# A change to a kernel

A Trainium2 kernel in raw Bass. Each change is traced through the code before it is run; then its result is given, and at the end why.

## The inputs

From the reference program:

~~~python
D_MODEL = 1024
BATCH = 1
SEQ = 256
DEPTH = 1
GDN_HEADS = 8
GDN_DK = 64
GDN_DV = 64
GDN_CONV = 4
GDN_CHUNK = 64
NSA_HEADS = 8
NSA_KV_GROUPS = 2
NSA_HPG = NSA_HEADS // NSA_KV_GROUPS
NSA_DH = 64
NSA_BRANCHES = 3
CMP_BLOCK = 32
CMP_STRIDE = 16
SEL_BLOCK = 64
N_SELECT = 16
WINDOW = 512
NSA_QBLOCK = 64
FORCE_BONUS = 1e4
REL_BUCKETS = 32
REL_MAX_DIST = 128
PEER_HEADS = 8
PEER_NKEYS = 128
PEER_N_EXPERTS = PEER_NKEYS * PEER_NKEYS
PEER_TOPK = 16
PEER_DQ = 256
PEER_DQH = PEER_DQ // 2
PEER_TOKBLOCK = 128
GDN_QKV_W = 2 * GDN_HEADS * GDN_DK + GDN_HEADS * GDN_DV
GDN_Z_W = GDN_HEADS * GDN_DV
GDN_BETA_W = GDN_HEADS
GDN_DECAY_W = GDN_HEADS
NSA_Q_W = NSA_HEADS * NSA_DH
NSA_KV_W = NSA_BRANCHES * 2 * NSA_KV_GROUPS * NSA_DH
NSA_GATE_W = NSA_HEADS * NSA_BRANCHES
MERGE_W = 2 * D_MODEL
N_IN = GDN_QKV_W + GDN_Z_W + GDN_BETA_W + GDN_DECAY_W + NSA_Q_W + NSA_KV_W + NSA_GATE_W + MERGE_W
RMS_EPS = 1e-6
NEG = -1e30
kernel_name = 'hybrid_gdn_nsa_peer_block'
def setup_inputs(seed: int = 0) -> dict:
    key = jax.random.key(seed)
    ks = jax.random.split(key, 24)
    f32 = jnp.float32
    def nrm(k, shape, sc):
        return jax.random.normal(k, shape, f32) * sc
    L = DEPTH
    dt = jnp.exp(jax.random.uniform(ks[5], (L, GDN_HEADS), f32, math.log(1e-3), math.log(1e-1)))
    return {
        'x': nrm(ks[0], (BATCH, SEQ, D_MODEL), 1.0),
        'rel_bias': nrm(ks[1], (REL_BUCKETS, NSA_HEADS), 0.5),
        'norm_final': 1.0 + nrm(ks[2], (D_MODEL,), 0.1),
        'norm_mix': 1.0 + nrm(ks[3], (L, D_MODEL), 0.1),
        'w_in': nrm(ks[4], (L, D_MODEL, N_IN), D_MODEL ** -0.5),
        'conv_w': nrm(ks[6], (L, GDN_CONV, GDN_QKV_W), GDN_CONV ** -0.5),
        'a_log': jnp.log(jax.random.uniform(ks[7], (L, GDN_HEADS), f32, 1.0, 16.0)),
        'dt_bias': dt + jnp.log(-jnp.expm1(-dt)),
        'gdn_norm': 1.0 + nrm(ks[8], (L, GDN_DV), 0.1),
        'cmp_pe_k': nrm(ks[9], (L, CMP_BLOCK, NSA_DH), 0.5),
        'cmp_pe_v': nrm(ks[10], (L, CMP_BLOCK, NSA_DH), 0.5),
        'cmp_w_k': nrm(ks[11], (L, CMP_BLOCK, NSA_DH, NSA_DH), (CMP_BLOCK * NSA_DH) ** -0.5),
        'cmp_w_v': nrm(ks[12], (L, CMP_BLOCK, NSA_DH, NSA_DH), (CMP_BLOCK * NSA_DH) ** -0.5),
        'w_branch_a': nrm(ks[13], (L, GDN_HEADS * GDN_DV, D_MODEL), (GDN_HEADS * GDN_DV) ** -0.5),
        'w_branch_b': nrm(ks[14], (L, NSA_HEADS * NSA_DH, D_MODEL), (NSA_HEADS * NSA_DH) ** -0.5),
        'w_out': nrm(ks[15], (L, D_MODEL, D_MODEL), D_MODEL ** -0.5),
        'norm_ffn': 1.0 + nrm(ks[16], (L, D_MODEL), 0.1),
        'w_query': nrm(ks[17], (L, D_MODEL, PEER_HEADS * PEER_DQ), D_MODEL ** -0.5),
        'sub_keys': nrm(ks[18], (L, PEER_HEADS, 2, PEER_NKEYS, PEER_DQH), PEER_DQH ** -0.5),
        'expert_u': nrm(ks[19], (L, PEER_N_EXPERTS, D_MODEL), D_MODEL ** -0.5),
        'expert_v': nrm(ks[20], (L, PEER_N_EXPERTS, D_MODEL), 0.5),
    }
def setup_inputs(seed=0):
    import zlib
    import numpy as np
    out = dict(_drawn_inputs(seed))
    spreads = {}
    factors = {}
    for name, (base, spread) in spreads.items():
        noise = np.random.default_rng([zlib.crc32(name.encode()), seed]).standard_normal(out[name].shape)
        drawn = base * np.exp(spread * noise) if base else spread * noise
        out[name] = __import__('jax').numpy.asarray(drawn.astype(out[name].dtype))
    for name, factor in factors.items():
        out[name] = (out[name] * factor).astype(out[name].dtype)
    return out
~~~

## The kernel

This version passes the check below. Parts that the changes do not touch are left out, as marked.

~~~python
from contextlib import ExitStack
import concourse.bass as bass
from concourse import mybir
P = 128
T = 256
TT_ = T // P
D = 1024
KT = D // P
H = 8
# ... lines 10 to 16 stand in the diff
EPS = 1e-6
NEG = -1e30
N_GDN, N_TOK, N_NSA, N_MERGE, N_CMP, N_AB, N_OUT, N_WQ, N_SK = 12, 8, 8, 16, 4, 8, 8, 16, 2
T_GDN = 0
T_TOK = T_GDN + N_GDN
T_NSA = T_TOK + N_TOK
T_MERGE = T_NSA + N_NSA
T_CMP = T_MERGE + N_MERGE
T_AB = T_CMP + N_CMP
T_OUT = T_AB + N_AB
T_WQ = T_OUT + N_OUT
T_SK = T_WQ + N_WQ
# ... lines 29 to 34 stand in the diff
C_FLIP = C_CMASK + 32
N_CONST = C_FLIP + 128
R_NM, R_NF, R_CW, R_PE, R_ALOG, R_DT, R_GN = 0, 8, 16, 64, 128, 136, 144
# ... lines 38 to 43 stand in the diff
AX = mybir.AxisListType
def build(nc, x, stream, consts, params, onehot, relb, nfinal, bias_scratch, out, debug=None):
    ctx = ExitStack()
    with ctx:
        def sb(name, shape, dt=F32):
            return ctx.enter_context(nc.sbuf_tensor(name, shape, dt))
        semaphores = {}
        def sem(name):
            if name not in semaphores:
                semaphores[name] = ctx.enter_context(nc.semaphore(name))
            return semaphores[name]
        ring = sb("ring", [P, NSLOT, 1024])
        xr = sb("xr", [P, TT_, D])
# ... lines 57 to 63 stand in the diff
        ident = cst[:, C_ID:C_ID + P]
        tri = cst[:, C_TRI:C_TRI + P]
        same = cst[:, C_SAME:C_SAME + P]
        ones = cst[:, C_ONES:C_ONES + P]
        iota = cst[:, C_IOTA:C_IOTA + P]
# ... lines 69 to 71 left out
        hT = at(0, 2048).rearrange("p (k t) -> p k t", k=KT)
# ... lines 73 to 94 left out
        nwT = at(25472, 1024).rearrange("p (i q t) -> p i q t", i=TT_, q=HP)
        AT = at(27520, 2048).rearrange("p (i h t) -> p i h t", i=TT_, h=H)
# ... lines 97 to 117 stand in the diff
        act_w = at(0, NKEYS * T).rearrange("p (e t) -> p e t", e=NKEYS)
        qT = at(16384, 4096).rearrange("p (n t) -> p n t", n=16)
# ... lines 120 to 126 left out
        cand2 = at(28544, 256)
        topv = at(28800, 256).rearrange("p (i h k) -> p i h k", i=TT_, h=H)
# ... lines 129 to 142 stand in the diff
        rms = sm(0, 8)
        sg = sm(8, 64).rearrange("p (i c) -> p i c", i=TT_)
        ga_ = sm(72, 16).rearrange("p (i h) -> p i h", i=TT_)
# ... lines 146 to 163 left out
        cmx = sm(496, 16).rearrange("p (i h) -> p i h", i=TT_)
        gs = sm(512, 16).rearrange("p (i h) -> p i h", i=TT_)
        gr = sm(528, 16).rearrange("p (i h) -> p i h", i=TT_)
# ... lines 167 to 173 stand in the diff
            return ps[:, b, a:a + n]
        def slot(n):
            return ring[:, n % NSLOT, :]
        def each(ap, n):
            return ap.unsqueeze(2).broadcast_to([ap.shape[0], ap.shape[1], n])
# ... lines 179 to 182 left out
        def _(sp):
            sp.dma_start(xr[:, :, :], x.rearrange("(i p) d -> p i d", p=P)).then_inc(sem("x_in"), 16)
            sp.dma_start(cst[:, :], consts).then_inc(sem("consts_in"), 16)
# ... lines 186 to 201 stand in the diff
        @block.tensor
        def _(pe):
            def mm(o, lhsT, rhs, start=True, stop=True):
                return pe.matmul(o, lhsT, rhs, start=start, stop=stop, skip_group_check=True)
            def arrived(n):
                pe.wait_ge(sem(f"slot{n % NSLOT}_in"), 16 * (n // NSLOT + 1))
            pe.wait_ge(sem("onehot_in"), 32)
            mm(bank(0, 0, N_E1)[0:H], rel[0:33, :], E[0:33, 0:N_E1]).then_inc(sem("bias_row_done"), 1)
# ... lines 210 to 214 left out
            m.then_inc(sem("bias_cmp_done"), 1)
            pe.wait_ge(sem("consts_in"), 16)
            for i in range(TT_):
                pe.wait_ge(sem("xn_ready"), i + 1)
                for half in range(2):
                    for j in range(4):
# ... lines 221 to 235 stand in the diff
            for k in range(N_TOK):
                arrived(T_TOK + k)
                w = slot(T_TOK + k)
# ... lines 239 to 242 left out
                m.then_inc(sem("tiles_used"), 1)
            for n in range(N_NSA):
                project(N_GDN + n, T_NSA + n)
            for f in range(6):
                part, i = f // 2, f % 2
                pe.wait_ge(sem("silu_done"), 4 * (part + 1))
# ... lines 249 to 262 left out
            for i in range(TT_):
                pe.wait_ge(sem("grhs_ready"), i + 1)
                for half in range(2):
                    if i == 1 and half == 1:
                        pe.wait_ge(sem("gcl_evac"), 1)
# ... lines 268 to 307 left out
                    m.then_inc(sem("tiles_used"), 1)
# ... lines 309 to 374 left out
            for lv in range(1, N_LEV):
# ... lines 376 to 381 left out
                for g in range(4):
# ... lines 383 to 386 left out
                    b0 = 4 + 2 * (g % 2)
# ... lines 388 to 441 left out
            for j in range(N_AB):
# ... lines 443 to 450 left out
                m.then_inc(sem("tiles_used"), 1)
            for k in range(N_OUT):
# ... lines 453 to 458 left out
                m.then_inc(sem("tiles_used"), 1)
            pe.wait_ge(sem("mix_ready"), N_AB)
            for i in range(TT_):
                pe.wait_ge(sem("xn2_ready"), i + 1)
                for half in range(2):
                    for j in range(4):
# ... lines 465 to 479 stand in the diff
                pe.wait_ge(sem("q_evac"), 8 * s + 8)
                for i in range(TT_):
                    for half in range(2):
# ... lines 483 to 485 left out
                        for j in range(4):
                            n = half * 4 + j
# ... lines 488 to 535 stand in the diff
                    for j in range(4):
                        k = half * 4 + j
                        m = pe.transpose(bank(2 * i + half, j * P, P), peerT[:, k, i * P:(i + 1) * P], ident)
                    m.then_inc(sem("peer_done"), 1)
        @block.scalar
# ... lines 541 to 562 stand in the diff
                   .then_inc(sem("tt_evac"), 1)
            act.wait_ge(sem("tok_evac"), TT_)
            act.activation(sg, tk[:, :, 0:32], ACT.Sigmoid).then_inc(sem("sg_ready"), 1)
            for n in range(N_MERGE):
# ... lines 567 to 572 stand in the diff
                    act.activation(ea, par_cols(R_ALOG, 8), ACT.Exp).then_inc(sem("ge_out"), 1)
                    act.wait_ge(sem("ssq_ready"), 1)
                    act.activation(rq, ssq, ACT.Sqrt).then_inc(sem("rq_root"), 1)
            act.wait_ge(sem("gcl_evac"), 1)
# ... lines 577 to 589 left out
            for f in range(8):
                act.wait_ge(sem("fT_done"), f + 1)
                act.activation(XT[:, f // 2, f % 2], bank(f % 4), ACT.Copy).then_inc(sem("fT_evac"), 1)
            for i in range(TT_):
                act.wait_ge(sem("pc_in"), i + 1)
                act.activation(pc[:, i], pc[:, i], ACT.Exp).then_inc(sem("pc_exp"), 1)
            for b in range(4):
                act.wait_ge(sem("BT_done"), b + 1)
                act.activation(BT[:, 2 * b:2 * b + 2, :], bank(b), ACT.Copy).then_inc(sem("BT_in"), 1)
            for i in range(TT_):
                act.wait_ge(sem("pcT_done"), i + 1)
                act.activation(pcT[:, i, :], bank(i, 0, P), ACT.Copy).then_inc(sem("pcT_evac"), 1)
# ... lines 602 to 617 left out
            for g in range(4):
                act.wait_ge(sem("T0_done"), g + 1)
                act.activation(Tm[:, g], bank(g), ACT.Copy).then_inc(sem("T_ready"), 1)
            for n in range(4 * (N_LEV - 1)):
# ... lines 622 to 624 left out
                act.activation(Yb[:, n % 4], bank(n % 4), ACT.Copy).then_inc(sem("Y_evac"), 1)
            for i in range(TT_):
                act.wait_ge(sem("nwT_done"), i + 1)
                act.activation(nwT[:, i], bank(i), ACT.Copy).then_inc(sem("nwT_evac"), 1)
            for c in range(T // CH):
                rows = slice(CH * (c % 2), CH * (c % 2) + CH)
                act.wait_ge(sem("o_done"), c + 1)
                act.activation(oa[rows, c // 2, :], ps[rows, 3, :], ACT.Copy).then_inc(sem("o_evac"), 1)
            act.wait_ge(sem("oss_ready"), 1)
            act.activation(osr, oss, ACT.Sqrt).then_inc(sem("osr_root"), 1)
            for i in range(TT_):
                act.wait_ge(sem("obT_done"), i + 1)
                act.activation(obT[:, :, i * P:(i + 1) * P], bank(i), ACT.Copy).then_inc(sem("obT_evac"), 1)
# ... lines 638 to 648 stand in the diff
                    tile_done(T_SK + s)
                else:
                    act.wait_ge(sem("key_sc_done"), 3 * s + f % 4 + 1)
                act.activation(sc[:, i, 8 * s + 4 * half:8 * s + 4 * half + 4, :], bank(4 + f % 4), ACT.Copy)\
                   .then_inc(sem("key_sc_evac"), 1)
# ... lines 654 to 676 stand in the diff
            act.wait_ge(sem("rms_mean"), 3)
            act.activation(rms[:, 4:6], rms[:, 2:4], ACT.Sqrt).then_inc(sem("rms_root"), 1)
        @block.vector
        def _(dve):
# ... lines 681 to 685 left out
            tt, ts, stt = dve.tensor_tensor, dve.tensor_scalar, dve.scalar_tensor_tensor
            def tile_done(n):
                dve.wait_ge(sem("tiles_used"), n + 1)
            def rms_scale(turn):
# ... lines 690 to 692 left out
                ts(rms[:, 2:4], rms[:, 0:2], 1.0 / D, EPS, ALU.mult, ALU.add).then_inc(sem("rms_mean"), 1)
                dve.wait_ge(sem("rms_root"), turn)
                link(dve.reciprocal(rms[:, 6:8], rms[:, 4:6]))
            dve.wait_ge(sem("bias_row_done"), 1)
            dve.tensor_copy(rrs[0:H, :], bank(0, 0, N_E1)[0:H]).then_inc(sem("bias_read"), 1)
            dve.wait_ge(sem("bias_cmp_done"), 1)
            for i in range(TT_):
                src = bank(1, i * NCMP * H, NCMP * H).rearrange("p (n h) -> p h n", h=H)
                dve.tensor_copy(bcmp[:, i, :, 0:NCMP], src).then_inc(sem("bias_read"), 1)
            dve.wait_ge(sem("x_in"), 16)
            rms_scale(1)
            for i in range(TT_):
                ts(junk[:, i, :], xr[:, i, :], rms[:, 6 + i:7 + i], None, ALU.mult).then_inc(sem("xn_ready"), 1)
            dve.wait_ge(sem("params_in"), 16)
            for f in range(4):
                i, half = f // 2, f % 2
# ... lines 709 to 714 stand in the diff
                link(ts(conv[:, n, :], pad[:, n, 0:T], par[:, c0:c0 + 1], None, ALU.mult))
                for j in range(1, 4):
                    m = stt(out=conv[:, n, :], in0=pad[:, n, j:j + T], scalar=par[:, c0 + j:c0 + j + 1],
# ... lines 718 to 728 left out
            for s in range(2):
                dve.wait_ge(sem("proj_evac"), N_GDN + (8 if s else 5))
                src = nsaf[:, 7 if s else 4, :].rearrange("p (m b) -> p b m", b=16)
                for a in range(2):
                    tt(kcpe[:, s, 16 * a:16 * a + 16, :], src[:, :, a:a + NCMP],
                       each(par_cols(R_PE + 32 * s + 16 * a, 16), NCMP), ALU.add).then_inc(sem("kcpe_ready"), 1)
# ... lines 735 to 738 left out
            ts(ssq, ssq, EPS, None, ALU.add).then_inc(sem("ssq_ready"), 1)
# ... lines 740 to 772 left out
            dve.tensor_copy(gcl, bank(4, 0, 32).rearrange("p (i c) -> p i c", i=TT_)).then_inc(sem("gcl_evac"), 1)
            dve.wait_ge(sem("gcl_evac"), 1)
            tt(ekd, gcl[:, :, 8:16], gcl[:, :, 0:8], ALU.subtract).then_inc(sem("ekd_in"), 1)
# ... lines 776 to 778 left out
            for i in range(TT_):
                tt(qd[:, i], qn[:, i], each(eg[:, i, :], DH), ALU.mult).then_inc(sem("gdn_rows_ready"), 1)
# ... lines 781 to 800 left out
            for g in range(2):
                rows = slice(DH * g, DH * g + DH)
                tile_done(T_CMP + 1)
                dve.tensor_copy(kcmpT[rows, 0:NCMP], ps[rows, g, 0:NCMP]).then_inc(sem("kvcmp_evac"), 1)
# ... lines 805 to 811 stand in the diff
                    link(stt(out=pc[:, i, 4 * g:4 * g + 4, 0:NCMP],
# ... lines 813 to 817 left out
            for i in range(TT_):
                dve.wait_ge(sem("pc_exp"), i + 1)
                link(dve.tensor_reduce(sums[:, i, :, 0], pc[:, i, :, 0:NCMP], AX.X, ALU.add))
                tt(pc[:, i], pc[:, i], over(cmask[:, i, :], H), ALU.mult).then_inc(sem("pc_ready"), 1)
            def branch_gates(i, b0, b1):
                gates = sg[:, i, 8:32].rearrange("p (h b) -> p h b", h=H)
                link(dve.reciprocal(coef[:, i, :, b0:b1], sums[:, i, :, b0:b1]))
                link(tt(coef[:, i, :, b0:b1], coef[:, i, :, b0:b1], gates[:, :, b0:b1], ALU.mult))
            for i in range(TT_):
                branch_gates(i, 0, 1)
                dve.wait_ge(sem("oc_done"), i + 1)
                tt(onsa[:, i, :].rearrange("p (h d) -> p h d", h=H), bank(2 + i).rearrange("p (h d) -> p h d", h=H),
                   each(coef[:, i, :, 0], DH), ALU.mult).then_inc(sem("oc_evac"), 1)
            dve.wait_ge(sem("BT_in"), 4)
            for n in range(TT_ * H):
# ... lines 833 to 838 left out
                stt(out=s, in0=bank(n % 2, 0, 2 * nk).rearrange("p (b j) -> p b j", b=2), scalar=DH ** -0.5,
                    in1=over(BT[:, h, T - nk:T], 2), op0=ALU.mult, op1=ALU.add).then_inc(sem("s_evac"), 1)
# ... lines 841 to 852 left out
            for n in range(4 * (N_LEV - 1)):
                g = n % 4
                b0 = 4 + 2 * (g % 2)
# ... lines 856 to 878 left out
            dve.wait_ge(sem("o_evac"), T // CH)
# ... lines 880 to 884 left out
            ts(oss, oss, 1.0 / DH, EPS, ALU.mult, ALU.add).then_inc(sem("oss_ready"), 1)
# ... lines 886 to 903 left out
            for i in range(TT_):
                ts(junk[:, i, :], xr[:, i, :], rms[:, 6 + i:7 + i], None, ALU.mult).then_inc(sem("xn2_ready"), 1)
            for f in range(4):
# ... lines 907 to 913 stand in the diff
                link(dve.match_replace(left, val[:, 0:8], src, -3e38))
# ... lines 915 to 937 left out
            for i in range(TT_):
                tt(gate[:, i], topv[:, i], each(topv[:, i, :, 0], TOPK), ALU.subtract).then_inc(sem("gate_in"), 1)
            dve.wait_ge(sem("gate_exp"), TT_)
            gsum = gs
            link(dve.tensor_reduce(gsum, gate, AX.X, ALU.add))
# ... lines 943 to 963 stand in the diff
                    xh = xr[:, i, 512 * half:512 * half + 512]
                    link(tt(xh, xh, bank(2 * i + half), ALU.add))
            rms_scale(3)
            dve.wait_ge(sem("nfinal_in"), 16)
            for i in range(TT_):
                stt(out=xr[:, i, :], in0=xr[:, i, :], scalar=rms[:, 6 + i:7 + i], in1=nfin, op0=ALU.mult,
# ... lines 970 to 982 stand in the diff
                    m = pool.tensor_scalar(grhs[:, i, h, :], tri, gg[:, i, h:h + 1], None, ALU.mult)
                m.then_inc(sem("grhs_ready"), 1)
            pool.wait_ge(sem("bias_row_out"), 16)
# ... lines 986 to 993 stand in the diff
                    .then_inc(sem("vcbd_in"), 16)
            pool.wait_ge(sem("am_evac"), 4)
            for g in range(4):
# ... lines 997 to 1000 left out
                pool.tensor_tensor(TT[:, g], over(ident, HP), TT[:, g], ALU.subtract).then_inc(sem("TT0_ready"), 1)
            pool.wait_ge(sem("gbc_done"), TT_)
            for lv in range(1, N_LEV):
                for g in range(4):
# ... lines 1005 to 1007 left out
                    pool.tensor_tensor(AbT[:, g], AT[:, i, p:H:2, :], over(level[:, lv, :], HP), ALU.mult)\
                        .then_inc(sem("AbT_ready"), 1)
# ... lines 1010 to 1029 stand in the diff
    k = np.arange(P)[:, None]
    i = np.arange(P)[None, :]
# ... lines 1032 to 1056 left out
def _layout(a):
    import numpy as np
    w_in = a["w_in"][0]
    stream = np.zeros((N_TILES, P, 1024), np.float32)
# ... lines 1061 to 1064 left out
    z0, b0, d0, q0, kv0, g0, m0 = 1536, 2048, 2056, 2064, 2576, 3344, 3368
# ... lines 1066 to 1113 left out
~~~

## The check

Each version is built for the chip and then run in the instruction-level simulator with its race detector on. The run must end, and the outputs must be finite and agree with the reference within bounds. A version can fail by a data race, a semaphore race, a deadlock, NaN or inf, wrong values, a read of memory that it has not written, or a refusal by the build. The simulator fills memory that was never written with NaN and refuses most reads of bytes that still belong to an earlier tile. The race detector takes semaphore waits and drains, with what follows from them, as order. Queue order serves between TensorE's matmuls and transposes, except in the row-tile case below; on another engine it does not order a compute instruction's write after an earlier compute instruction's read, whatever the distance. It also counts as data races, when nothing orders them, two engines on one PSUM bank and 32-partition quadrant, reads included; two matmuls from different row tiles of one tiling mode into one bank and quadrant; and two Pool instructions in which different Q7 cores both read or both write the same 16 partitions, the cores being counted from each operand's start partition. A wait on an engine's compute instruction covers its earlier compute instructions. Most reads of SBUF or PSUM bytes last written under another tensor's name are refused, padding included.

## Change 1, to the kernel above

~~~diff
--- before.py
+++ after.py
@@ -10,7 +10,7 @@
 HP = H // 2
 DH = 64
 CH = 64
-NSLOT = 8
+NSLOT = 4
 NKEYS = 128
 TOPK = 16
 NCMP = (T - 32) // 16 + 1
@@ -29,6 +29,12 @@
 T_U = T_SK + N_SK
 T_V = T_U + NKEYS
 N_TILES = T_V + NKEYS
+GROUP = 8
+HALF = NKEYS // 2
+SPLIT = ([T_GDN + n for n in range(N_GDN)] + [T_NSA + n for n in range(N_NSA)]
+         + [T_MERGE + n for n in range(N_MERGE)] + [T_WQ + n for n in range(N_WQ)])
+M_U = len(SPLIT)
+SPLIT = SPLIT + list(range(T_U, N_TILES))
 C_ID, C_TRI, C_SAME, C_ONES, C_IOTA, C_LEV = 0, 128, 256, 384, 512, 640
 N_LEV = 6
 C_CMASK = C_LEV + N_LEV * 128
@@ -38,6 +44,7 @@
 N_PAR = 208
 N_E1, N_E2 = 384, 511
 F32 = mybir.dt.float32
+F32R = mybir.dt.float32r
 U32 = mybir.dt.uint32
 ALU = mybir.AluOpType
 ACT = mybir.ActivationFunctionType
@@ -57,7 +64,10 @@
         cst = sb("cst", [P, N_CONST])
         par = sb("par", [P, N_PAR])
         small = sb("small", [P, 640])
-        arena = sb("arena", [P, 40208])
+        arena = sb("arena", [P, 35200])
+        wsplit = sb("wsplit", [P, 2, 2, 1024], F32R)
+        hsplit = sb("hsplit", [P, 2, KT, T], F32R)
+        asplit = sb("asplit", [P, 2, 2, T], F32R)
         ps = ctx.enter_context(nc.psum_tensor("ps", [P, 8, 512], F32))
         def at(off, n):
             return arena[:, off:off + n]
@@ -97,21 +107,21 @@
         mixT = at(27520, 2048).rearrange("p (k t) -> p k t", k=KT)
         attnT = at(29568, 2048).rearrange("p (i h t) -> p i h t", i=TT_, h=H)
         TT = at(31616, 2048).rearrange("p (g h j) -> p g h j", g=4, h=HP)
-        AbT = at(33664, 2048).rearrange("p (g h j) -> p g h j", g=4, h=HP)
-        grhs = at(33664, 2048).rearrange("p (i h t) -> p i h t", i=TT_, h=H)
-        kd = at(35712, 1024).rearrange("p (i h d) -> p i h d", i=TT_, h=H)
-        kd_f = at(35712, 1024).rearrange("p (i c) -> p i c", i=TT_)
-        Sb = at(36736, 1024).rearrange("p (b j) -> p b j", b=2)
-        PT = at(37760, 1024).rearrange("p (b j) -> p b j", b=2)
-        vcbd = at(38784, 512)
-        kcmpT = at(39296, 16)
-        vcs = at(39312, 128)
-        bcmp = at(39440, 256).rearrange("p (i h n) -> p i h n", i=TT_, h=H)
-        pc = at(39696, 256).rearrange("p (i h n) -> p i h n", i=TT_, h=H)
-        pc_f = at(39696, 256).rearrange("p (i c) -> p i c", i=TT_)
-        pcT = at(39952, 256).rearrange("p (i t) -> p i t", i=TT_)
-        rrs = at(36736, 384)
-        E = at(33664, N_E1 + N_E2)
+        AbT = at(4096, 2048).rearrange("p (g h j) -> p g h j", g=4, h=HP)
+        grhs = at(27520, 2048).rearrange("p (i h t) -> p i h t", i=TT_, h=H)
+        kd = at(33664, 1024).rearrange("p (i h d) -> p i h d", i=TT_, h=H)
+        kd_f = at(33664, 1024).rearrange("p (i c) -> p i c", i=TT_)
+        Sb = at(3072, 1024).rearrange("p (b j) -> p b j", b=2)
+        PT = at(26496, 1024).rearrange("p (b j) -> p b j", b=2)
+        vcbd = at(10496, 512)
+        kcmpT = at(11008, 16)
+        vcs = at(11024, 128)
+        bcmp = at(34688, 256).rearrange("p (i h n) -> p i h n", i=TT_, h=H)
+        pc = at(34944, 256).rearrange("p (i h n) -> p i h n", i=TT_, h=H)
+        pc_f = at(34944, 256).rearrange("p (i c) -> p i c", i=TT_)
+        pcT = at(11152, 256).rearrange("p (i t) -> p i t", i=TT_)
+        rrs = at(32600, 384)
+        E = at(25472, N_E1 + N_E2)
         kcpe = at(31616, 960).rearrange("p (s l n) -> p s l n", s=2, l=32)
         junk = at(27520, 2048).rearrange("p (i c) -> p i c", i=TT_)
         sq = at(29568, 2048).rearrange("p (i c) -> p i c", i=TT_)
@@ -129,14 +139,14 @@
         topi_u = at(29056, 256).bitcast(U32).rearrange("p (i h k) -> p i h k", i=TT_, h=H)
         ab_u = at(29312, 512).bitcast(U32).rearrange("p (s i c) -> p s i c", s=2, i=TT_)
         ab_f = at(29824, 512).rearrange("p (s i c) -> p s i c", s=2, i=TT_)
-        e_f = at(37632, 512).rearrange("p (s i c) -> p s i c", s=2, i=TT_)
-        gate = at(38144, 256).rearrange("p (i h k) -> p i h k", i=TT_, h=H)
-        gate_f = at(38144, 256).rearrange("p (i c) -> p i c", i=TT_)
-        h2T = at(32768, 2048).rearrange("p (k t) -> p k t", k=KT)
-        egT = at(34816, 768).rearrange("p (s t) -> p s t", s=3)
-        ohA = at(35584, 2048).rearrange("p (t j) -> p t j", t=16)
-        ohB = at(37632, 2048).rearrange("p (t j) -> p t j", t=16)
-        nfin = at(32768, 1024)
+        e_f = at(33536, 512).rearrange("p (s i c) -> p s i c", s=2, i=TT_)
+        gate = at(34048, 256).rearrange("p (i h k) -> p i h k", i=TT_, h=H)
+        gate_f = at(34048, 256).rearrange("p (i c) -> p i c", i=TT_)
+        h2T = at(0, 2048).rearrange("p (k t) -> p k t", k=KT)
+        egT = at(32768, 768).rearrange("p (s t) -> p s t", s=3)
+        ohA = at(33536, 1024).rearrange("p (t j) -> p t j", t=8)
+        ohB = at(34560, 512).rearrange("p (t j) -> p t j", t=8)
+        nfin = at(33536, 1024)
         peerT = at(0, 2048).rearrange("p (k t) -> p k t", k=KT)
         def sm(off, n):
             return small[:, off:off + n]
@@ -167,7 +177,6 @@
         oss = sm(544, 16).rearrange("p (i h) -> p i h", i=TT_)
         osr = sm(560, 16).rearrange("p (i h) -> p i h", i=TT_)
         rel = sm(576, 8)
-        k2s = sm(584, 16)
         def par_cols(off, n):
             return par[:, off:off + n]
         def bank(b, a=0, n=512):
@@ -186,16 +195,21 @@
             sp.dma_start(par[:, :], params).then_inc(sem("params_in"), 16)
             sp.dma_start(E[0:33, :], onehot).then_inc(sem("onehot_in"), 16)
             sp.dma_start(rel[0:33, :], relb).then_inc(sem("onehot_in"), 16)
-            for s in range(NSLOT):
-                sp.dma_start(slot(s), stream[s]).then_inc(sem(f"slot{s}_in"), 16)
-            def refill(group, s):
-                sp.wait_ge(sem("tiles_used"), group * NSLOT + (s - NSLOT + 1))
-                sp.dma_start(slot(s), stream[group * NSLOT + s]).then_inc(sem(f"slot{s}_in"), 16)
-            with sp.Fori(1, N_TILES // NSLOT, 1) as group:
+            def load(n):
+                sp.dma_start(slot(n), stream[n]).then_inc(sem(f"slot{n % NSLOT}_in"), 16)
+            for n in range(T_U + NSLOT):
+                if n >= NSLOT:
+                    old = n - NSLOT
+                    if old in SPLIT:
+                        sp.wait_ge(sem("lo_ready"), 2 * SPLIT.index(old) + 2)
+                    else:
+                        sp.wait_ge(sem("tiles_used"), old + 1)
+                load(n)
+            with sp.Fori(0, (N_TILES - T_U) // NSLOT - 1, 1) as turn:
                 for s in range(NSLOT):
-                    refill(group, s)
-            for s in range(N_TILES % NSLOT):
-                refill(N_TILES // NSLOT, s)
+                    n = T_U + NSLOT + s
+                    sp.wait_ge(sem("lo_ready"), turn * (2 * NSLOT) + 2 * (M_U + s + 1))
+                    sp.dma_start(slot(n), stream[turn * NSLOT + n]).then_inc(sem(f"slot{n % NSLOT}_in"), 16)
             sp.wait_ge(sem("out_ready"), TT_)
             sp.dma_start(out.rearrange("(i p) d -> p i d", p=P), xr[:, :, :]).then_inc(sem("stored"), 16)
             sp.wait_ge(sem("stored"), 16)
@@ -221,15 +235,20 @@
                         k = half * 4 + j
                         m = pe.transpose(bank(4 + 2 * i + half, j * P, P), junk[:, i, k * P:(k + 1) * P], ident)
                     m.then_inc(sem("hT_done"), 1)
+            def by_h(b, ms, past=0):
+                for half in range(2):
+                    pe.wait_ge(sem("lo_ready"), past * 2 + (2 * ms + half + 1))
+                    ks = range(4 * half, 4 * half + 4)
+                    for a, c in ((0, 0), (1, 0), (0, 1)):
+                        for k in ks:
+                            m = mm(bank(b, 0, T), wsplit[:, ms % 2, a, k * P:(k + 1) * P], hsplit[:, c, k, :],
+                                   start=(half == 0 and a == 0 and c == 0 and k == 0), stop=(half == 1 and c == 1 and k == KT - 1))
+                    m.then_inc(sem("tiles_used" if half else "half_used"), 1)
             def project(n, tile):
-                arrived(tile)
                 if n >= 4:
                     pe.wait_ge(sem("proj_evac"), n - 3)
-                w = slot(tile).rearrange("p (k m) -> p k m", k=KT)
-                for k in range(KT):
-                    m = mm(bank(n % 4, 0, T), w[:, k, :], hT[:, k, :], start=(k == 0), stop=(k == KT - 1))
-                m.then_inc(sem("tiles_used"), 1)
-            pe.wait_ge(sem("hT_ready"), 4)
+                by_h(n % 4, SPLIT.index(tile))
+            pe.wait_ge(sem("hT_split"), 4)
             pe.wait_ge(sem("bias_read"), 3)
             for n in range(N_GDN):
                 project(n, T_GDN + n)
@@ -465,15 +484,11 @@
                         k = half * 4 + j
                         m = pe.transpose(bank(2 * i + half, j * P, P), junk[:, i, k * P:(k + 1) * P], ident)
                     m.then_inc(sem("h2T_done"), 1)
-            pe.wait_ge(sem("h2T_ready"), 4)
+            pe.wait_ge(sem("hT_split"), 8)
             for n in range(N_WQ):
-                arrived(T_WQ + n)
                 if n >= 4:
                     pe.wait_ge(sem("q_evac"), n - 3)
-                w = slot(T_WQ + n).rearrange("p (k m) -> p k m", k=KT)
-                for k in range(KT):
-                    m = mm(bank(n % 4, 0, T), w[:, k, :], h2T[:, k, :], start=(k == 0), stop=(k == KT - 1))
-                m.then_inc(sem("tiles_used"), 1)
+                by_h(n % 4, SPLIT.index(T_WQ + n))
             for s in range(N_SK):
                 arrived(T_SK + s)
                 w = slot(T_SK + s).rearrange("p (n k) -> p n k", n=8)
@@ -488,48 +503,55 @@
                             m = mm(bank(4 + f % 4, j * P, P), qT[:, s * 8 + n, i * P:(i + 1) * P], w[:, n, :],
                                    start=(j == 0))
                         m.then_inc(sem("tiles_used" if f % 4 == 3 else "key_sc_done"), 1)
-            def expert_in(group, s):
-                n = T_U + s
-                pe.wait_ge(sem(f"slot{n % NSLOT}_in"), group * 16 + 16 * (n // NSLOT + 1))
-                pe.wait_ge(sem("u_evac"), group * NSLOT + (s + 1))
-                w = slot(n).rearrange("p (k m) -> p k m", k=KT)
-                for k in range(KT):
-                    m = mm(bank(s % 4, 0, T), w[:, k, :], h2T[:, k, :], start=(k == 0), stop=(k == KT - 1))
-                m.then_inc(sem("tiles_used"), 1)
-            with pe.Fori(0, NKEYS // NSLOT, 1) as group:
-                for s in range(NSLOT):
-                    expert_in(group, s)
+            groups = HALF // GROUP
+            def activations(group, s):
+                pe.wait_ge(sem("u_evac"), group * GROUP + (s + 1))
+                by_h(s % 4, M_U + s, group * GROUP)
+            def gates(turn, group, s, b0):
+                n = turn * HALF + s
+                pe.wait_ge(sem("oh_ready"), group * GROUP + (n + 1))
+                pe.wait_ge(sem("weighed"), group * GROUP + (n + 1))
+                for j in range(4):
+                    t = 4 * (s % 2) + j
+                    m = mm(bank(b0 + s % 2, j * HALF, HALF), ohA[:, t, :], ohB[:, t, :], start=(j == 0))
+                m.then_inc(sem("G_done"), 1)
+            def outputs(group, s, first=False):
+                ms = M_U + NKEYS + s
+                pe.wait_ge(sem("a_lo_ready"), group * GROUP + (s + 1))
+                for half in range(2):
+                    pe.wait_ge(sem("lo_ready"), group * (2 * GROUP) + (2 * ms + half + 1))
+                    for c in range(4 * half, 4 * half + 4):
+                        for a, b in ((0, 0), (1, 0), (0, 1)):
+                            m = mm(bank(4 + c // 2, (c % 2) * T, T), wsplit[:, ms % 2, a, c * P:(c + 1) * P],
+                                   asplit[:, s % 2, b, :],
+                                   start=(first and s == 0 and c % 2 == 0 and a == 0 and b == 0), stop=False)
+                    m.then_inc(sem("tiles_used" if half else "half_used"), 1)
+            with pe.Fori(0, groups, 1) as group:
+                for s in range(GROUP):
+                    activations(group, s)
             pe.wait_ge(sem("choice_ready"), 1)
             for s in range(3):
                 for i in range(TT_):
                     src = gate_f[:, i, :] if s == 2 else e_f[:, s, i, :]
                     m = pe.transpose(bank(4 + s, i * P, P), src, ident)
             m.then_inc(sem("egT_done"), 1)
+            pe.wait_ge(sem("egT_read"), 1)
+            with pe.Fori(0, groups, 1) as group:
+                for s in range(GROUP):
+                    gates(0, group, s, 4)
+                    activations(group + groups, s)
             pe.wait_ge(sem("u_evac"), NKEYS + 4)
-            pe.sem_inc(sem("G_done"), 4)
-            with pe.Fori(0, T // 16, 1) as group:
-                for q in range(4):
-                    pe.wait_ge(sem("ohA_ready"), group * 4 + (q + 1))
-                    pe.wait_ge(sem("ohB_ready"), group * 2 + (q // 2 + 1))
-                    pe.wait_ge(sem("weighed"), group * 4 + (q + 1))
-                    for j in range(4):
-                        t = 4 * q + j
-                        m = mm(bank(q, j * P, P), ohA[:, t, :], ohB[:, t, :], start=(j == 0))
-                    m.then_inc(sem("G_done"), 1)
-            pe.wait_ge(sem("egT_read"), 1)
-            pe.wait_ge(sem("weighed"), T // 4 + 4)
-            def expert_out(group, s, first):
-                n = T_V + s
-                pe.wait_ge(sem(f"slot{n % NSLOT}_in"), group * 16 + 16 * (n // NSLOT + 1))
-                for c in range(KT):
-                    m = mm(bank(4 + c // 2, (c % 2) * T, T), slot(n)[:, c * P:(c + 1) * P],
-                           act_w[:, group * NSLOT + s, :], start=(first and s == 0 and c % 2 == 0), stop=False)
-                m.then_inc(sem("tiles_used"), 1)
-            for s in range(NSLOT):
-                expert_out(0, s, True)
-            with pe.Fori(1, NKEYS // NSLOT, 1) as group:
-                for s in range(NSLOT):
-                    expert_out(group, s, False)
+            pe.wait_ge(sem("weighed"), HALF + 2)
+            for s in range(GROUP):
+                gates(1, 0, s, 0)
+                outputs(0, s, first=True)
+            with pe.Fori(1, groups, 1) as group:
+                for s in range(GROUP):
+                    gates(1, group, s, 0)
+                    outputs(group, s)
+            with pe.Fori(groups, 2 * groups, 1) as group:
+                for s in range(GROUP):
+                    outputs(group, s)
             pe.wait_ge(sem("peerT_ready"), 4)
             for i in range(TT_):
                 for half in range(2):
@@ -541,22 +563,49 @@
         def _(act):
             def tile_done(n):
                 act.wait_ge(sem("tiles_used"), n + 1)
+            def split(ms, past=0):
+                n = SPLIT[ms]
+                for half in range(2):
+                    cols = slice(512 * half, 512 * half + 512)
+                    act.wait_ge(sem(f"slot{n % NSLOT}_in"), past * (16 // NSLOT) + 16 * (n // NSLOT + 1))
+                    if ms >= 2:
+                        if half == 0:
+                            act.wait_ge(sem("half_used"), past + (ms - 1))
+                        else:
+                            act.wait_ge(sem("tiles_used"), past + (SPLIT[ms - 2] + 1))
+                    act.activation(wsplit[:, ms % 2, 0, cols], slot(n)[:, cols], ACT.Copy)\
+                       .then_inc(sem("hi_ready"), 1)
+            def split_h(turn):
+                for f in range(4):
+                    i, half = f // 2, f % 2
+                    act.wait_ge(sem("hT_ready"), 4 * turn + f + 1)
+                    part = slice(4 * half, 4 * half + 4), slice(i * P, (i + 1) * P)
+                    act.activation(hsplit[:, 0, part[0], part[1]], hT[:, part[0], part[1]], ACT.Copy)\
+                       .then_inc(sem("hT_hi"), 1)
+            split(0)
             act.wait_ge(sem("rms_mean"), 1)
             act.activation(rms[:, 4:6], rms[:, 2:4], ACT.Sqrt).then_inc(sem("rms_root"), 1)
+            split(1)
+            split_h(0)
             act.wait_ge(sem("pad_zero"), 1)
             for n in range(N_GDN + 2):
                 if n < N_GDN:
                     tile_done(T_GDN + n)
                     act.activation(pad[:, n, 3:259], bank(n % 4, 0, T), ACT.Copy).then_inc(sem("proj_evac"), 1)
+                    if n + 2 < N_GDN:
+                        split(n + 2)
                 if n >= 2:
                     act.wait_ge(sem("conv_done"), n - 1)
                     act.activation(conv[:, n - 2, :], conv[:, n - 2, :], ACT.Silu).then_inc(sem("silu_done"), 1)
+            split(N_GDN)
+            split(N_GDN + 1)
             tile_done(T_TOK + N_TOK - 1)
             for i in range(TT_):
                 act.activation(zs[:, i, :], bank(4 + 2 * i), ACT.Silu).then_inc(sem("z_evac"), 1)
             for n in range(N_NSA):
                 tile_done(T_NSA + n)
                 act.activation(nsaf[:, n, :], bank((N_GDN + n) % 4, 0, T), ACT.Copy).then_inc(sem("proj_evac"), 1)
+                split(N_GDN + n + 2)
             for f in range(6):
                 act.wait_ge(sem("tt_done"), f + 1)
                 act.activation(qkvt[:, f % 2, 512 * (f // 2):][:, 0:512], bank(4 + f % 4), ACT.Copy)\
@@ -567,6 +616,8 @@
                 tile_done(T_MERGE + n)
                 act.activation(mg[:, n, :], bank((N_GDN + N_NSA + n) % 4, 0, T), ACT.Sigmoid)\
                    .then_inc(sem("proj_evac"), 1)
+                if n + 2 < N_MERGE:
+                    split(N_GDN + N_NSA + n + 2)
                 if n == 3:
                     act.wait_ge(sem("ge_in"), 1)
                     act.activation(ge, ge, ACT.Exp).then_inc(sem("ge_out"), 1)
@@ -638,11 +689,15 @@
             for i in range(TT_):
                 act.wait_ge(sem("oaT_done"), i + 1)
                 act.activation(oaT[:, :, i * P:(i + 1) * P], bank(5 + i), ACT.Copy).then_inc(sem("oaT_evac"), 1)
+            split(N_GDN + N_NSA + N_MERGE)
+            split(N_GDN + N_NSA + N_MERGE + 1)
             act.wait_ge(sem("rms_mean"), 2)
             act.activation(rms[:, 4:6], rms[:, 2:4], ACT.Sqrt).then_inc(sem("rms_root"), 1)
+            split_h(1)
             for n in range(N_WQ):
                 tile_done(T_WQ + n)
                 act.activation(qT[:, n, :], bank(n % 4, 0, T), ACT.Copy).then_inc(sem("q_evac"), 1)
+                split(N_GDN + N_NSA + N_MERGE + n + 2)
             for f in range(8):
                 s, i, half = f // 4, (f // 2) % 2, f % 2
                 if f % 4 == 3:
@@ -654,23 +709,45 @@
             act.wait_ge(sem("q_evac"), N_WQ)
             act.sem_inc(sem("u_evac"), 4)
             act.preload_act_table(ACT.Gelu_apprx_tanh)
+            groups = HALF // GROUP
             def gelu(group, s):
-                act.wait_ge(sem("tiles_used"), group * NSLOT + (T_U + s + 1))
-                act.activation(act_w[:, group * NSLOT + s, :], bank(s % 4, 0, T), ACT.Gelu_apprx_tanh)\
+                act.wait_ge(sem("tiles_used"), group * GROUP + (T_U + s + 1))
+                act.activation(act_w[:, group * GROUP + s, :], bank(s % 4, 0, T), ACT.Gelu_apprx_tanh)\
                    .then_inc(sem("u_evac"), 1)
-            with act.Fori(0, NKEYS // NSLOT // 2, 1) as group:
-                for s in range(NSLOT):
+                split(M_U + s + 2, group * GROUP)
+            with act.Fori(0, groups, 1) as group:
+                for s in range(GROUP):
                     gelu(group, s)
             act.wait_ge(sem("gate_in"), TT_)
             for i in range(TT_):
                 act.activation(gate[:, i], gate[:, i], ACT.Exp).then_inc(sem("gate_exp"), 1)
+            act.wait_ge(sem("egT_done"), 1)
+            act.activation(egT[:, :, :], ps[:, 4:7, 0:T], ACT.Copy).then_inc(sem("egT_read"), 1)
             act.preload_act_table(ACT.Gelu_apprx_tanh)
-            with act.Fori(NKEYS // NSLOT // 2, NKEYS // NSLOT, 1) as group:
-                for s in range(NSLOT):
+            with act.Fori(groups, 2 * groups, 1) as group:
+                for s in range(GROUP):
                     gelu(group, s)
-            act.wait_ge(sem("egT_done"), 1)
-            m = act.activation(egT[:, :, :], ps[:, 4:7, 0:T], ACT.Copy)
-            m.then_inc(sem("egT_read"), 1)
+            def split_a(row, buf):
+                act.activation(asplit[:, buf, 0, :], row, ACT.Copy).then_inc(sem("a_hi_ready"), 1)
+            def out_step(group, s, ahead=True):
+                act.wait_ge(sem("tiles_used"), group * GROUP + (T_V + s))
+                split_a(act_w[:, group * GROUP + (s + 1), :], (s + 1) % 2)
+                if ahead:
+                    split(M_U + NKEYS + s + 2, group * GROUP)
+            act.wait_ge(sem("weighed"), HALF + 2)
+            split_a(act_w[:, 0, :], 0)
+            with act.Fori(0, groups - 1, 1) as group:
+                for s in range(GROUP):
+                    out_step(group, s)
+            for s in range(GROUP - 1):
+                out_step(groups - 1, s)
+            act.wait_ge(sem("weighed"), 2 * HALF + 2)
+            out_step(groups - 1, GROUP - 1)
+            with act.Fori(groups, 2 * groups - 1, 1) as group:
+                for s in range(GROUP):
+                    out_step(group, s)
+            for s in range(GROUP - 1):
+                out_step(2 * groups - 1, s, ahead=s < GROUP - 2)
             act.wait_ge(sem("tiles_used"), N_TILES)
             for b in range(4):
                 act.activation(peerT[:, 2 * b:2 * b + 2, :], bank(4 + b), ACT.Copy).then_inc(sem("peerT_ready"), 1)
@@ -709,6 +786,14 @@
                 dve.wait_ge(sem("hT_done"), f + 1)
                 tt(hT[:, 4 * half:4 * half + 4, i * P:(i + 1) * P], bank(4 + f).rearrange("p (k t) -> p k t", k=4),
                    each(par_cols(R_NM + 4 * half, 4), P), ALU.mult).then_inc(sem("hT_ready"), 1)
+            def split_h(turn):
+                for f in range(4):
+                    i, half = f // 2, f % 2
+                    dve.wait_ge(sem("hT_hi"), 4 * turn + f + 1)
+                    part = slice(4 * half, 4 * half + 4), slice(i * P, (i + 1) * P)
+                    tt(hsplit[:, 1, part[0], part[1]], hT[:, part[0], part[1]],
+                       hsplit[:, 0, part[0], part[1]].bitcast(F32), ALU.subtract).then_inc(sem("hT_split"), 1)
+            split_h(0)
             for n in range(N_GDN):
                 dve.wait_ge(sem("proj_evac"), n + 1)
                 c0 = R_CW + 4 * n
@@ -805,7 +890,7 @@
             for g in range(2):
                 tile_done(T_CMP + 3)
                 dve.tensor_copy(vcs[0:NCMP, g * DH:(g + 1) * DH], ps[0:NCMP, 2 + g, 0:DH]).then_inc(sem("kvcmp_evac"), 1)
-            dve.wait_ge(sem("nsa_zero"), 2)
+            dve.wait_ge(sem("nsa_zero"), 1)
             for i in range(TT_):
                 for g in range(2):
                     dve.wait_ge(sem("sc_done"), 2 * i + g + 1)
@@ -907,7 +992,8 @@
                 i, half = f // 2, f % 2
                 dve.wait_ge(sem("h2T_done"), f + 1)
                 tt(h2T[:, 4 * half:4 * half + 4, i * P:(i + 1) * P], bank(f).rearrange("p (k t) -> p k t", k=4),
-                   each(par_cols(R_NF + 4 * half, 4), P), ALU.mult).then_inc(sem("h2T_ready"), 1)
+                   each(par_cols(R_NF + 4 * half, 4), P), ALU.mult).then_inc(sem("hT_ready"), 1)
+            split_h(1)
             def best16(val, idx, src, left):
                 link(dve.max(val[:, 0:8], src))
                 dve.max_index(idx[:, 0:8], val[:, 0:8], src)
@@ -943,21 +1029,55 @@
             link(dve.reciprocal(gr, gsum))
             link(tt(gate[:, 0], gate[:, 0], each(gr[:, 0, :], TOPK), ALU.mult))
             tt(gate[:, 1], gate[:, 1], each(gr[:, 1, :], TOPK), ALU.mult).then_inc(sem("choice_ready"), 1)
+            groups = HALF // GROUP
+            def one_hots(turn, group, s):
+                for j in range(4):
+                    t, col = 4 * (s % 2) + j, 4 * s + j
+                    dve.tensor_scalar(ohA[:, t, :], iota, egT[:, 0, bass.ds(group * (4 * GROUP) + col, 1)],
+                                      egT[:, 2, bass.ds(group * (4 * GROUP) + col, 1)], ALU.is_equal, ALU.mult)
+                    m = dve.tensor_scalar(ohB[:, t, :], iota[:, turn * HALF:(turn + 1) * HALF],
+                                          egT[:, 1, bass.ds(group * (4 * GROUP) + col, 1)], None, ALU.is_equal)
+                m.then_inc(sem("oh_ready"), 1)
+            def weigh(turn, group, s, b0):
+                n = turn * HALF + s
+                dve.wait_ge(sem("G_done"), group * GROUP + (n + 1))
+                aw = act_w[:, turn * HALF:(turn + 1) * HALF, bass.ds(group * (4 * GROUP) + 4 * s, 4)]
+                tt(aw, aw, bank(b0 + s % 2, 0, 4 * HALF).rearrange("p (t e) -> p e t", t=4), ALU.mult)\
+                    .then_inc(sem("weighed"), 1)
+            def rest(group, s):
+                dve.wait_ge(sem("a_hi_ready"), group * GROUP + (s + 1))
+                tt(asplit[:, s % 2, 1, :], act_w[:, group * GROUP + s, :], asplit[:, s % 2, 0, :].bitcast(F32),
+                   ALU.subtract).then_inc(sem("a_lo_ready"), 1)
             dve.wait_ge(sem("egT_read"), 1)
+            dve.sem_inc(sem("weighed"), 2)
+            dve.wait_ge(sem("u_evac"), HALF + 4)
+            one_hots(0, 0, 0)
+            with dve.Fori(0, groups - 1, 1) as group:
+                for s in range(GROUP):
+                    weigh(0, group, s, 4)
+                    one_hots(0, group, s + 1)
+            for s in range(GROUP):
+                weigh(0, groups - 1, s, 4)
+                if s < GROUP - 1:
+                    one_hots(0, groups - 1, s + 1)
+            one_hots(1, 0, 0)
+            rest(0, 0)
             dve.wait_ge(sem("u_evac"), NKEYS + 4)
-            dve.sem_inc(sem("weighed"), 4)
-            with dve.Fori(0, T // 16, 1) as group:
-                for q in range(4):
-                    dve.wait_ge(sem("G_done"), group * 4 + (q + 1))
-                    for j in range(4):
-                        t = 4 * q + j
-                        m = ts(ohA[:, t, :], iota, egT[:, 0, bass.ds(group * 16 + t, 1)],
-                               egT[:, 2, bass.ds(group * 16 + t, 1)], ALU.is_equal, ALU.mult)
-                    m.then_inc(sem("ohA_ready"), 1)
-                for q in range(4):
-                    dve.wait_ge(sem("G_done"), group * 4 + (q + 5))
-                    aw = act_w[:, :, bass.ds(group * 16 + 4 * q, 4)]
-                    tt(aw, aw, bank(q).rearrange("p (t e) -> p e t", t=4), ALU.mult).then_inc(sem("weighed"), 1)
+            with dve.Fori(0, groups - 1, 1) as group:
+                for s in range(GROUP):
+                    weigh(1, group, s, 0)
+                    one_hots(1, group, s + 1)
+                    rest(group, s + 1)
+            for s in range(GROUP):
+                weigh(1, groups - 1, s, 0)
+                if s < GROUP - 1:
+                    one_hots(1, groups - 1, s + 1)
+                rest(groups - 1, s + 1)
+            with dve.Fori(groups, 2 * groups - 1, 1) as group:
+                for s in range(GROUP):
+                    rest(group, s + 1)
+            for s in range(GROUP - 1):
+                rest(2 * groups - 1, s + 1)
             for i in range(TT_):
                 for half in range(2):
                     dve.wait_ge(sem("peer_done"), 2 * i + half + 1)
@@ -970,13 +1090,22 @@
                     op1=ALU.mult).then_inc(sem("out_ready"), 1)
         @block.gpsimd
         def _(pool):
+            def rest(ms, past=0):
+                for half in range(2):
+                    cols = slice(512 * half, 512 * half + 512)
+                    pool.wait_ge(sem("hi_ready"), past * 2 + (2 * ms + half + 1))
+                    pool.tensor_tensor(wsplit[:, ms % 2, 1, cols], slot(SPLIT[ms])[:, cols],
+                                       wsplit[:, ms % 2, 0, cols].bitcast(F32), ALU.subtract)\
+                        .then_inc(sem("lo_ready"), 1)
             pool.memset(pad[:, :, 0:3], 0.0).then_inc(sem("pad_zero"), 1)
             pool.memset(pc, 0.0).then_inc(sem("nsa_zero"), 1)
-            pool.memset(vcbd, 0.0).then_inc(sem("nsa_zero"), 1)
+            rest(0)
+            rest(1)
             pool.wait_ge(sem("bias_read"), 1)
             pool.dma_start(bias_scratch, rrs[0:H, :]).then_inc(sem("bias_row_out"), 16)
+            for ms in range(2, N_GDN + N_NSA + N_MERGE):
+                rest(ms)
             pool.wait_ge(sem("consts_in"), 16)
-            pool.wait_ge(sem("bias_cmp_done"), 1)
             pool.wait_ge(sem("g_ready"), 1)
             for i in range(TT_):
                 for h in range(H):
@@ -986,8 +1115,10 @@
             pool.wait_ge(sem("tiles_used"), T_CMP)
             pool.dma_start(BTrev, bass.AP(bias_scratch.tensor, 0, [[1, P], [N_E1, H], [1, T]]))\
                 .then_inc(sem("BTrev_in"), 16)
+            pool.wait_ge(sem("gcl_evac"), 1)
+            pool.memset(vcbd, 0.0).then_inc(sem("vcbd_zero"), 1)
+            pool.wait_ge(sem("vcbd_zero"), 1)
             pool.wait_ge(sem("kvcmp_evac"), 4)
-            pool.wait_ge(sem("nsa_zero"), 2)
             for h in range(H):
                 g = h // 4
                 pool.dma_start(vcbd[16 * h:16 * h + NCMP, h * DH:(h + 1) * DH], vcs[0:NCMP, g * DH:(g + 1) * DH])\
@@ -1010,20 +1141,15 @@
             pool.wait_ge(sem("Y_done"), 4 * (N_LEV - 1))
             pool.memset(vn, 0.0).then_inc(sem("scan_zero"), 1)
             pool.memset(S, 0.0).then_inc(sem("scan_zero"), 1)
-            pool.wait_ge(sem("u_evac"), NKEYS + 4)
+            for ms in range(N_GDN + N_NSA + N_MERGE, M_U + 2):
+                rest(ms)
+            with pool.Fori(0, 2 * NKEYS // GROUP - 1, 1) as group:
+                for s in range(GROUP):
+                    rest(M_U + s + 2, group * GROUP)
+            for s in range(GROUP - 2):
+                rest(M_U + 2 * NKEYS - GROUP + s + 2)
+            pool.wait_ge(sem("weighed"), 2 * HALF + 2)
             pool.dma_start(nfin, nfinal.partition_broadcast(P)).then_inc(sem("nfinal_in"), 16)
-            pool.wait_ge(sem("egT_read"), 1)
-            with pool.Fori(0, T // 16, 1) as group:
-                pool.tensor_copy(k2s, egT[:, 1, bass.ds(group * 16, 16)]).then_inc(sem("k2_here"), 1)
-                pool.wait_ge(sem("k2_here"), group + 1)
-                for hb in range(2):
-                    pool.wait_ge(sem("G_done"), group * 4 + (2 * hb + 2))
-                    pool.sem_inc(sem("ohB_free"), 1)
-                    for t in range(8 * hb, 8 * hb + 8):
-                        m = pool.tensor_scalar(ohB[:, t, :], iota, k2s[:, t:t + 1], None, ALU.is_equal)
-                    m.then_inc(sem("ohB_ready"), 1)
-                pool.wait_ge(sem("ohB_ready"), group * 2 + 2)
-                pool.sem_inc(sem("k2_free"), 1)
 def _constants():
     import math
     import numpy as np
~~~

### Trace

1. The diff, in order.
- NSLOT 8→4. SPLIT lists 12+8+16+16=52 tiles (M_U=52), then the U and V tiles.
- The arena shrinks. wsplit, hsplit and asplit arrive as F32R, and many arena offsets move. k2s goes.
- SP: loads wait `lo_ready` or `tiles_used`.
- PE: `by_h` does the projections, with `gates`, `activations` and `outputs` interleaved.
- ACT: `split`, `split_h`, `split_a`, `out_step`.
- DVE: lo parts of hsplit and asplit, one-hots, two weighing turns, `nsa_zero` 2→1.
- Pool: `rest` writes the lo weights. The vcbd memset moves, the `bias_cmp_done` wait goes, and nfin waits `weighed`.

2. Space. Bytes per partition: ring 16384, xr 8192, cst 1568·4=6272, par 832, small 2560, arena 140800, wsplit 16384, hsplit 16384, asplit 4096. The sum is 211904. The Trainium skill's SBUF page gives about 208 KiB usable, which is 212992. It fits with about 1,000 to spare.

3. Ring loads. T_U=82. The static loop loads 0..85, with `old` up to 81. The Fori runs 256/4−1=63 turns and loads 252 tiles, ending at 337. On turn 0, s=0, tile 86 waits lo_ready 2·53=106, which is both halves of ms=52 (tile 82), the previous owner of that slot. Pool's read follows ACT's through `hi_ready`, so both readers are covered. TOK, CMP, AB, OUT and SK tiles are released by `tiles_used`.

4. wsplit reuse. `split(ms)` half 0 waits half_used ≥ ms−1, so half 0 of ms−2 is complete. Half 1 waits tiles_used ≥ SPLIT[ms−2]+1. Pool writes lo only after that `hi_ready`, and PE waits lo_ready 2ms+half+1. With past=8, slot semaphores advance 8·4=32, two uses of the slot, which is right. Each trip moves ms by 8, which is even, so parity holds.

5. Does every ms get split and rested once? ACT: 0, 1; GDN gives 2..11; then 12, 13; NSA gives 14..21; MERGE gives 22..35; then 36, 37; WQ gives 38..53; gelu gives 54..181; out_step gives 182 through 52+128+120+5+2=307. Pool: 0..35, 36..53, 31·8 from 54 to 301, then six to 307. Both reach 307, the last index.

6. Does Pool's long `rest` run ahead of grhs deadlock? rest(35) needs ACT's split at MERGE n=13, hence PE's MERGE projections. ACT computes `ge_out` at n==3, so at least four MERGE tiles precede g_ready. ACT waits `gcl_evac` only after all sixteen, which suggests PE projects all of them before its grhs wait. PE lines 249-262 are left out, so this rests on a consistent reading and not on a shown line.

7. WQ start. ACT's split(36) needs tile 64, whose slot waits for tile 60 to be used. The printed ACT work preceding it (obT, oaT) is already issued, and no printed line makes OUT wait on later ACT work. At n=15, split(53) needs tile 83. Its old tile 79 is ms=51, split at n=13. No cycle.

8. hsplit. ACT waits hT_ready 4·turn+f+1. DVE waits hT_hi, which also orders its own write of hT before its read. PE waits hT_split 4, then 8. h2T and hT are both at(0,2048), so `split_h(1)` reads the right bytes. On turn 1, ACT has already waited for every MERGE tile, so hsplit is free.

9. `by_h` arithmetic. start is only at half 0, a=c=k=0. The PSUM page says this clears the bank's bits; later k accumulate. Products hi·hi, lo·hi and hi·lo are summed over k 0..3, then 4..7, matching the column halves. The dropped lo·lo term is of second order. The Trainium skill does not say how F32R rounds, but the residuals are formed against the written hi. The operands are both F32R.

10. Arena in the expert phase. act_w is 0..32768, egT 32768..33536, ohA 33536..34560, ohB 34560..35072, under 35200. ohA overlays e_f and gate. PE reads those before egT_done, ACT then gives egT_read, and DVE waits it: closed, DVE's own earlier reads included. The first gelu half writes 0..16384. The second half covers qT and the top-k buffers only after egT_done, which follows choice_ready.

11. Turn 0 of gates. DVE adds 2 to weighed. Gate n waits weighed ≥ n+1, so weigh n−2 is done and bank 4+s%2 is free. one_hots(n+1) follows G_done ≥ n+1, so gate n−1 has finished with that buffer. Trip 0: oh_ready 1, weighed 2. Last: oh_ready 64, weighed 65. Columns reach 32·7+31=255. DVE weighs rows 0..63 while ACT writes rows 64..127, which are disjoint.

12. Turn 1. one_hots(1,0,0) makes oh_ready 65, then rest(0,0) waits a_hi_ready 1. ACT gives it after gelu and weighed ≥66. PE's remaining activations need no DVE action beyond turn 0, so there is no cycle. Gates use banks 0,1 after u_evac 132; outputs use banks 4..7 after weighed 66. The first output at even c starts each bank; odd c finds its bits clear and overwrites.

13. asplit. out_step(s) waits T_V+s, so outputs(s−1), the last user of buffer (s+1)%2, has finished. a_hi_ready for row r is r+1, matching DVE and PE. Could step 63 block? It waits weighed 130. weigh(1,63) needs gate 63 after outputs(62); row 63's hi was given at step 62. Row 64 is therefore read only after its last weighing, also by DVE through a_hi_ready 65.

14. End. nfin (33536..34560) covers ohA after weighed 130, hence after every gate read. peerT overwrites rows 0..7 after tiles_used 338, which covers earlier ACT and DVE reads through a_lo_ready. Transposes into banks 0..3 wait peerT_ready, after weighed 130.

15. Moved early buffers. E is 25472..26367, junk starts at 27520. rrs is 32600..32984, above kcpe's end 32576. kd, bcmp and pc are adjacent without overlap. grhs shares junk's bytes, whose transposes are finished before hT_ready. Its `bias_cmp_done` wait guarded E, which no longer overlaps. vcbd's memset follows gcl_evac, and its DMAs wait vcbd_zero. DVE's nsa_zero 1 covers pc's only memset. Occupants near 3072, 4096, 10496 and 26496, and the ordering of AT's writes against grhs reads, stand in left-out lines.

16. Weighing. No printed line gives a fault. The riskiest new access is the in-place weighing of act_w beside its split; `act.wait_ge(sem("weighed"), 2 * HALF + 2)` closes it for rows 64 and up, and the HALF+2 wait for the lower ones. Remaining doubt lies in the hidden arena tenants and PE's MERGE placement. The forecast is a pass.

Verdict before the run: it passes the check (chance of passing: 80 in 100).

### Result

The version passed the check.

## Why change 1 passed

A near version deadlocked:

~~~text
DeadlockException: Deadlock detected!
simulate(): machine quiescent with 25 timeline(s) still parked — deadlock:
  Core 0: PL waits for ACT, ACT waits for SP, SP waits for PE, PE waits for PL.
  The program has branches, so an instruction said to be still to come may never run.
  Core 0: PL is stuck at I-9130 (TensorTensor, kernel.py:1091): hi_ready (Sem194) is 72 and must be >= 73. ACT I-4791 (Activation, kernel.py:576) would add 1, but comes 1 instruction after I-4790, where ACT is stuck; 127 more instructions would add to it.
  Core 0: ACT is stuck at I-4790 (EventSema
~~~

From that version to this one:

~~~diff
--- before.py
+++ after.py
@@ -593,8 +593,11 @@
                     tile_done(T_GDN + n)
                     act.activation(pad[:, n, 3:259], bank(n % 4, 0, T), ACT.Copy).then_inc(sem("proj_evac"), 1)
-                    split(n + 2)
+                    if n + 2 < N_GDN:
+                        split(n + 2)
                 if n >= 2:
                     act.wait_ge(sem("conv_done"), n - 1)
                     act.activation(conv[:, n - 2, :], conv[:, n - 2, :], ACT.Silu).then_inc(sem("silu_done"), 1)
+            split(N_GDN)
+            split(N_GDN + 1)
             tile_done(T_TOK + N_TOK - 1)
             for i in range(TT_):
@@ -614,5 +617,6 @@
                 act.activation(mg[:, n, :], bank((N_GDN + N_NSA + n) % 4, 0, T), ACT.Sigmoid)\
                    .then_inc(sem("proj_evac"), 1)
-                split(N_GDN + N_NSA + n + 2)
+                if n + 2 < N_MERGE:
+                    split(N_GDN + N_NSA + n + 2)
                 if n == 3:
                     act.wait_ge(sem("ge_in"), 1)
@@ -686,4 +690,6 @@
                 act.wait_ge(sem("oaT_done"), i + 1)
                 act.activation(oaT[:, :, i * P:(i + 1) * P], bank(5 + i), ACT.Copy).then_inc(sem("oaT_evac"), 1)
+            split(N_GDN + N_NSA + N_MERGE)
+            split(N_GDN + N_NSA + N_MERGE + 1)
             act.wait_ge(sem("rms_mean"), 2)
             act.activation(rms[:, 4:6], rms[:, 2:4], ACT.Sqrt).then_inc(sem("rms_root"), 1)
@@ -1098,5 +1104,5 @@
             pool.wait_ge(sem("bias_read"), 1)
             pool.dma_start(bias_scratch, rrs[0:H, :]).then_inc(sem("bias_row_out"), 16)
-            for ms in range(2, N_GDN + N_NSA + N_MERGE + 2):
+            for ms in range(2, N_GDN + N_NSA + N_MERGE):
                 rest(ms)
             pool.wait_ge(sem("consts_in"), 16)
@@ -1136,5 +1142,5 @@
             pool.memset(vn, 0.0).then_inc(sem("scan_zero"), 1)
             pool.memset(S, 0.0).then_inc(sem("scan_zero"), 1)
-            for ms in range(N_GDN + N_NSA + N_MERGE + 2, M_U + 2):
+            for ms in range(N_GDN + N_NSA + N_MERGE, M_U + 2):
                 rest(ms)
             with pool.Fori(0, 2 * NKEYS // GROUP - 1, 1) as group:
~~~

The place most easily broken was how far ahead ACT and Pool split weights before the attention phase. `if n + 2 < N_MERGE:` ends ACT's early splits at ms 35, and `for ms in range(2, N_GDN + N_NSA + N_MERGE):` ends Pool's early `rest` there too. SPLIT[35] is tile 43, the last MERGE tile. The WQ splits start only after `oaT_evac`, and Pool's `rest(36)` follows its scan memsets.

In the near version ACT called `split(36)` at MERGE n=14. SPLIT[36] is tile 64, so it needs slot 0 at 16·(64//4+1)=272. SP loads in order and may load tile 64 only after `tiles_used` reaches 61, past OUT tile 60. Pool's early loop ran to ms 37, so it sat at `rest(36)`, whose first half waits `hi_ready` 2·36+1=73. The message shows exactly 72 against 73, and gives PL waits for ACT, ACT for SP, SP for PE, PE for PL. PE's wait is likely `grhs_ready`, because Pool makes grhs only after that loop; the truncated message does not name it. The deciding rule is in the code: each engine issues in order, so a split-ahead must not wait on a ring slot whose release needs later work of the waiting engine, or of an engine that is itself waiting for that split, as Pool is here.

On a chip. No chip run of this version is shown, and a pass in the simulator leaves that open.

The trace in hindsight. The forecast was right. Step 6 decided it: it asks whether Pool's long `rest` blocks grhs and ends that loop at ms 35. Step 7 adds that tile 64's slot waits for tile 60. Neither joins the two into the cycle, and step 16 names the weighing of act_w as the riskiest access instead.

Step 6 rested on left-out PE lines, as it said, and step 15 left some arena tenants open. The pass settles both doubts for the simulator's check only.

To carry over. When a ring gets shallower and engines prepare tiles ahead, find for the first tile of each later phase which older tile frees its slot, and check that this tile's use needs nothing that the waiting engines issue only afterwards.
